# A change to a kernel

A Trainium2 kernel in raw Bass. Each change is traced through the code before it is run; then its result is given, and at the end why.

## The inputs

From the reference program:

~~~python
D_MODEL = 1024
BATCH = 1
SEQ = 512
DEPTH = 2
HEAD_DIM = 64
FOURIER_WIDTH = D_MODEL // 4
FOURIER_CH = HEAD_DIM
N_FOURIER_GROUPS = FOURIER_WIDTH // FOURIER_CH
ATTN_WIDTH = D_MODEL // 2
N_Q_HEADS = ATTN_WIDTH // HEAD_DIM
N_KV_HEADS = 2
KV_WIDTH = N_KV_HEADS * HEAD_DIM
MEM_WIDTH = D_MODEL // 4
N_MEM_HEADS = MEM_WIDTH // HEAD_DIM
N_MEM = 256
MIX_WIDTH = FOURIER_WIDTH + ATTN_WIDTH + MEM_WIDTH
IN_WIDTH = FOURIER_WIDTH + ATTN_WIDTH + 2 * KV_WIDTH + MEM_WIDTH
WINDOW = 128
BLOCK = 128
ROPE_THETA = 10000.0
D_FF = -(-8 * D_MODEL // (3 * 256)) * 256
EPS = 1e-6
NEG_INF = -1e30
D_FF_2 = 2816
NORM_EPS = 1e-6
LRU_WIDTH = 512
LRU_HEADS = 8
LRU_HEAD_DIM = LRU_WIDTH // LRU_HEADS
LRU_CONV_WIDTH = 4
LRU_C = 8.0
MLA_HEADS = 8
QK_NOPE_DIM = 64
QK_ROPE_DIM = 32
V_HEAD_DIM = 64
Q_LORA_RANK = 384
KV_LORA_RANK = 256
Q_BLOCK = 128
CONV_CH = 512
CONV_WIDTH = 31
N_BRANCH = 3
IN_A = 2 * LRU_WIDTH
IN_B = Q_LORA_RANK + KV_LORA_RANK + QK_ROPE_DIM
def setup_inputs(seed=0):
    out = dict(first_inputs(seed))
    for name, value in second_inputs(seed + 1).items():
        if name != "x":
            out[name + "_2"] = value
    return out
def setup_inputs(seed=0):
    import zlib
    import numpy as np
    out = dict(_drawn_inputs(seed))
    spreads = {}
    factors = {'sink': 8.0,
     'ffn1_norm_2': 8.0,
     'mix_norm_2': 4.463,
     'lru_conv_b_2': 2.886,
     'lru_b_gate_2': 25.369,
     'q_norm_2': 8.0,
     'kv_norm_2': 8.0,
     'conv_dw_b_2': 20.977,
     'conv_ln_g_2': 64.0,
     'conv_ln_b_2': 64.0,
     'conv_b_out_2': 47.665,
     'ffn2_norm_2': 8.0,
     'final_norm_2': 21.48,
     'b_in_2': 2.826}
    for name, (base, spread) in spreads.items():
        noise = np.random.default_rng([zlib.crc32(name.encode()), seed]).standard_normal(out[name].shape)
        drawn = base * np.exp(spread * noise) if base else spread * noise
        out[name] = __import__('jax').numpy.asarray(drawn.astype(out[name].dtype))
    for name, factor in factors.items():
        out[name] = (out[name] * factor).astype(out[name].dtype)
    return out
~~~

## The kernel

This version passes the check below. Parts that the changes do not touch are left out, as marked.

~~~python
from contextlib import ExitStack
import numpy as np
import concourse.bass as bass
from concourse import mybir
F32 = mybir.dt.float32
F32R = mybir.dt.float32r
I32 = mybir.dt.int32
ALU = mybir.AluOpType
ACT = mybir.ActivationFunctionType
P = 128
DEPTH = 2
SEQ = 512
# ... lines 13 to 15 left out
MEM = 256
# ... lines 17 to 29 left out
CONV_TAPS = 31
LRU_TAPS = 4
# ... lines 32 to 74 left out
CONSTS = {}
def constants():
# ... lines 77 to 90 left out
    before = np.where(i[None, :] >= i[:, None], 0.0, MASKED)
    add("window", np.concatenate([before, np.zeros((P, P)), causal], axis=1))
    rot = rotate_half(P, HEAD // 2)
    add("rot_q", rot)
# ... lines 95 to 109 left out
class Tally:
# ... lines 111 to 116 left out
    def apart(self, eng):
        if self.turn is not None:
            eng.sem_inc(self.carrier, 1)
    def one(self, name, by=1):
        self.n[name] = self.n.get(name, 0) + by
        return by
    def now(self, name):
        value = self.n.get(name, 0)
        if self.turn is not None and self.per_turn.get(name, 0):
            value = self.turn * self.per_turn[name] + value
        return value
    def next(self, name, by=1):
        self.one(name, by)
        return self.now(name)
    def turns(self, eng, first, end, per_turn, label):
        start = dict(self.n)
        eng.sem_inc(self.carrier, 1)
        with eng.Fori(first, end) as turn:
            self.per_turn = per_turn
            self.turn = turn
            for name, n in per_turn.items():
                self.n[name] = self.n.get(name, 0) - first * n
            shifted = dict(self.n)
            yield turn
            for name in set(self.n):
                made = self.n[name] - shifted.get(name, 0)
                if name in per_turn and made == 0:
                    self.n[name] = start.get(name, 0)
                    continue
                if made != per_turn.get(name, 0):
                    self.wrong.append((label, name, made, self.eng_name))
                self.n[name] = start.get(name, 0) + (end - first) * made
# ... lines 149 to 170 left out
def two_blocks(nc, t, out):
# ... lines 172 to 174 left out
    def place(name, shape, dt=F32, at=None):
        size = 4 * int(np.prod(shape[1:]))
        offset = top[0] if at is None else at
        if at is None:
# ... lines 179 to 202 left out
    rs_b = place("rs_b", [P, SEQ])
# ... lines 204 to 279 left out
    mem_tok = place("mem_tok", [P, MEM // P, D], at=REGION_B)
    memT = place("memT", [P, DC, MEM], at=REGION_B + 8 * KB)
    y_mix = in_b("y_mix", [P, DC, SEQ])
    zfT = in_b("zfT", [P, 2, SEQ])
    qT = in_b("qT", [P, 4, SEQ])
# ... lines 285 to 288 left out
    kmT = in_b("kmT", [P, 2, MEM])
    vmT = in_b("vmT", [P, 2, MEM])
# ... lines 291 to 293 left out
    c1 = {name: in_b("c_" + name, [P, CONSTS[name][1]])
          for name in ("window", "rot_q", "dup0", "rot_k0", "dup1", "rot_k1", "dft_cos", "dft_sin")}
    m_hi = in_b("m_hi", [P, DC, MEM], F32R)
    m_lo = in_b("m_lo", [P, DC, MEM], F32R)
# ... lines 298 to 324 left out
    def window_quads(q, k, v):
        quads = []
        for kv in range(2):
            for b in range(TC):
# ... lines 329 to 335 left out
                quads.append(dict(rows=rows, n=(end - first) * P, vs=vs, sink=4 * kv,
                                  mask=c1["window"][:, (first - b + 1) * P:(end - b + 1) * P],
                                  out=y_mix[:, 2 + 2 * kv:4 + 2 * kv, b * P:(b + 1) * P]))
        return quads
    def memory_quads(q, k, v):
        quads = []
        for pair in range(MEM_HEADS // 2):
            for c in range(2):
# ... lines 344 to 347 left out
                vs = [[v[:, j, h * HEAD:(h + 1) * HEAD] for h in (2 * pair, 2 * pair + 1)] for j in range(MEM // P)]
                quads.append(dict(rows=rows, n=MEM, vs=vs, sink=None, mask=causal[:, 0:MEM],
                                  out=y_mix[:, 6 + pair, 2 * c * P:2 * (c + 1) * P].rearrange("p (t e) -> p t e", t=2)))
        return quads
    def mla_row(r):
        return slice(r * (r + 1) // 2 * P, (r + 1) * (r + 2) // 2 * P)
    stack = ExitStack()
    with stack:
        G = [stack.enter_context(nc.psum_tensor(f"products{i}", [P, 2, SEQ], F32)) for i in range(2)]
        B4, B5, B6, B7 = (stack.enter_context(nc.psum_tensor(f"small{i}", [P, SEQ], F32)) for i in range(4))
        sems = {}
        def sem(name):
            sems[name] = stack.enter_context(nc.semaphore(name))
            return sems[name]
        raw_loaded = [sem("raw_loaded0"), sem("raw_loaded1")]
        hi_ready = sem("hi_ready")
        lo_ready = sem("lo_ready")
        piece_done = sem("piece_done")
        read_out = [sem("read_out0"), sem("read_out1")]
        consts_loaded, x_loaded, rows_zeroed = sem("consts_loaded"), sem("x_loaded"), sem("rows_zeroed")
        rows_loaded, pos_loaded, turned = sem("rows_loaded"), sem("pos_loaded"), sem("turned")
        turn_copied, angle, table = sem("turn_copied"), sem("angle"), sem("table")
        soft_in, soft_exp, setup_done = sem("soft_in"), sem("soft_exp"), sem("setup_done")
        sin_done = sem("sin_done")
        x_ready = sem("x_ready")
        src_ready = sem("src_ready")
        ah_ready, al_ready = sem("ah_ready"), sem("al_ready")
        sq_ready, sq_used = sem("sq_ready"), sem("sq_used")
        totals_ready = sem("totals_ready")
        sum_ready = sem("sum_ready")
        pow_asked, pow_done = sem("pow_asked"), sem("pow_done")
        diag_ready = sem("diag_ready")
        root_asked, root_done = sem("root_asked"), sem("root_done")
        dve_step, act_step, pool_step = sem("dve_step"), sem("act_step"), sem("pool_step")
        silu_ready, h_ready, hh_ready, hl_ready = (sem(n) for n in ("silu_ready", "h_ready", "hh_ready", "hl_ready"))
        half_ready, half_hi, half_lo = sem("half_ready"), sem("half_hi"), sem("half_lo")
        seven_done, part_copied = sem("seven_done"), sem("part_copied")
        sums_ready, form_hi, form_lo = sem("sums_ready"), sem("form_hi"), sem("form_lo")
        c11_ready, c21_ready, c22_ready = sem("c11_ready"), sem("c21_ready"), sem("c22_ready")
        tok_done, stat_ready, y_scaled, z_ready = (sem(n) for n in ("tok_done", "stat_ready", "y_scaled", "z_ready"))
        mem_loaded, c1_loaded, wf_zeroed, wf_loaded, dft_loaded = (
            sem(n) for n in ("mem_loaded", "c1_loaded", "wf_zeroed", "wf_loaded", "dft_loaded"))
        rot_ready, rot_used, rope_ready = sem("rot_ready"), sem("rot_used"), sem("rope_ready")
        swap_ready, swap_copied = sem("swap_ready"), sem("swap_copied")
        four_ready, four_copied = sem("four_ready"), sem("four_copied")
        s_ready, m_ready, e_ready, p_ready = (sem(n) for n in ("s_ready", "m_ready", "e_ready", "p_ready"))
        t_ready, pt_ready, o_ready, o_used = (sem(n) for n in ("t_ready", "pt_ready", "o_ready", "o_used"))
        fill_done, fill_read = sem("fill_done"), sem("fill_read")
        gate_zeroed, gate_loaded = sem("gate_zeroed"), sem("gate_loaded")
        branch_ready = sem("branch_ready")
        bias_done, xa_ready = sem("bias_done"), sem("xa_ready")
        gates_ready, sig_ready, e2_ready, v_ready = (sem(n) for n in ("gates_ready", "sig_ready", "e2_ready", "v_ready"))
        conv_done, mean_ready, centred, ln_ready = (sem(n) for n in ("conv_done", "mean_ready", "centred", "ln_ready"))
        gate_ready, merged_ready = sem("gate_ready"), sem("merged_ready")
        gain_loaded, tok_copied, x_added = sem("gain_loaded"), sem("tok_copied"), sem("x_added")
        final_ready, stored = sem("final_ready"), sem("stored")
        Tally.carrier = sem("wait_carrier")
        row_loads = row_copies(t, rows, columns)
        n_setup_loads = 5
# ... lines 407 to 411 left out
        score_banks = [B4[:], B5[:], B6[:], B7[:]]
        fill_bank, out_bank = G[0][:, 0, :], G[0][:, 1, :]
        window = window_quads(qT, kT, v_tok)
        quads = window + memory_quads(zmT, kmT, vm_tok)
# ... lines 416 to 418 left out
        def turn_bank(n):
            return G[1][:, n % 2, :]
        mix_squares = [tile[:, i, :] for tile, n in ((kT, 2), (qT, 4), (zmT, 2)) for i in range(n)]
# ... lines 422 to 424 left out
        mla_out = [G[0][:, 0, :], G[0][:, 1, :]]
        conv_squares = [glu[:, i, :] for i in range(LC)]
        lru_tanh, lru_square = (lru_tmp[:, 0, :], lru_tmp[:, 1, :]), (lru_tmp[:, 2, :], rs_b[:])
# ... lines 428 to 432 left out
        def token_banks(p):
            return ([G[p][:, 0, :], G[p][:, 1, :], G[1 - p][:, 0, :], G[1 - p][:, 1, :]], [B4[:], B5[:], B6[:], B7[:]])
# ... lines 435 to 437 left out
        def z_bank(pair):
            return G[pair][:, 0, 0:HALF]
        def y_bank(pair):
            return G[pair][:, 1, 0:HALF]
        def w_bank(pair):
            return (B4, B5)[pair][:, 0:HALF]
# ... lines 444 to 451 left out
        def p7_tile(v):
            return rs_b[:, v % 2 * HALF:(v % 2 + 1) * HALF]
# ... lines 454 to 536 left out
        def _(pe):
# ... lines 538 to 543 left out
            def piece(blocks, first=True, last=True, n=SEQ, fresh=None, hooks=None, signals=True, into=0, ends=False,
# ... lines 545 to 547 left out
                if first:
                    pe.wait_ge(read_out[pair], c.next(f"read_out{pair}"))
                order = [(b, k) for b, (_, terms) in enumerate(blocks) for k in range(len(terms))]
                if fresh or pairs is not None:
                    order.sort(key=lambda at: at[1])
                for b, k in order:
# ... lines 554 to 559 left out
                    if pairs is not None and b == 0 and k % 2 == 0:
                        pe.wait_ge(hl_ready, pairs + k // 2 + 1)
                    for q, (w, x) in enumerate(((w_hi, hi), (w_hi, lo), (w_lo, hi))):
                        mm = pe.matmul(G[pair][0:m, into + b, 0:n], w[:, s, at:at + m], x,
# ... lines 564 to 575 left out
            def by_tokens(hi, lo, halves, before, last_stage=False):
                p = c.group % 2
                scaled = c.now("y_scaled")
                for half, (banks, units) in enumerate(zip(token_banks(p), halves)):
                    if half and last_stage:
                        pe.wait_ge(tok_copied, 2 * TC)
                    for u, chunks in enumerate(units):
# ... lines 583 to 587 left out
                        elif not half and not u:
                            order.sort(key=lambda at: at[1] // 2)
                        for n, t in order:
# ... lines 591 to 593 left out
                            for q, (x, w) in enumerate(((hi, w_hi), (lo, w_hi), (hi, w_lo))):
                                mm = pe.matmul(banks[t], x[:, k, t * P:(t + 1) * P], w[:, s, n * SEQ:(n + 1) * SEQ],
# ... lines 596 to 603 left out
                banks = turned_banks(p)
                def turn(i, t):
                    return pe.transpose(banks[i][:, t * P:(t + 1) * P], y_tok[:, t, i * P:(i + 1) * P], ident[:])
# ... lines 607 to 620 left out
            def sum_channels(n=SEQ):
                pe.wait_ge(sq_used, c.now("sq_used"))
                for i in range(n // P):
                    mm = pe.matmul(B7[:, i:i + 1], X[:, 1, i * P:(i + 1) * P], ones[:, 0:1], start=True, stop=True)
                mm.then_inc(sum_ready, 1)
            def sum_groups(totals, columns=B7[:]):
# ... lines 627 to 631 left out
                mm.then_inc(sum_ready, 1)
            def spread_groups(totals, banks):
                for bank, total in zip(banks, totals):
                    pe.wait_ge(diag_ready, c.next("diag_ready"))
                    pe.matmul(bank, ones[:], total, start=True, stop=True).then_inc(sum_ready, 1)
            def spread(n=SEQ):
                pe.wait_ge(diag_ready, c.next("diag_ready"))
                pe.matmul(B7[:, 0:n], ones[:], X[:, 1, 0:n], start=True, stop=True).then_inc(sum_ready, 1)
            def seven():
# ... lines 641 to 643 left out
                for v, name in SEVEN_ORDER:
                    slot, pair = (first_unit + v) % 2, (first_group + v) % 2
                    if name == "P1":
                        w, x, out, starts = "A11", "B11", z_bank(pair), True
                        pe.wait_ge(form_lo, at["form_lo"] + 3 * v + 1)
                        if v < 2:
                            pe.wait_ge(read_out[pair], c.now(f"read_out{pair}") + 1)
                        else:
                            pe.wait_ge(part_copied, at["part_copied"] + COPY_AT[v - 2, "P3"])
                    elif name == "P7":
# ... lines 654 to 657 left out
                    elif name == "P6":
                        w, x, out, starts = "S2", "T2", z_bank(pair), False
                        pe.wait_ge(part_copied, at["part_copied"] + COPY_AT[v, "P1"])
                    elif name == "P4":
# ... lines 662 to 665 left out
                    elif name == "P2":
# ... lines 667 to 669 left out
                    elif name == "P5":
# ... lines 671 to 693 left out
            def x_by_tokens(first):
                for m in range(first, first + 4):
# ... lines 696 to 698 left out
                    for j in range(4):
                        mm = pe.transpose((B4, B5, B6, B7)[m % 4][:, j * P:(j + 1) * P],
# ... lines 701 to 760 left out
            def all_read_out():
                for p in range(2):
                    pe.wait_ge(read_out[p], c.now(f"read_out{p}") + 1)
            pe.wait_ge(consts_loaded, c.next("consts_loaded", 16 * n_setup_loads))
            pe.wait_ge(x_loaded, 16)
            for i in range(DC):
                if i >= 2:
                    pe.wait_ge(turn_copied, i - 1)
                for tc in range(TC):
                    mm = pe.transpose((B4, B5)[i % 2][:, tc * P:(tc + 1) * P], x_tok[:, tc, i * P:(i + 1) * P], ident[:])
                mm.then_inc(turned, 1)
            pe.wait_ge(rows_loaded, c.next("rows_loaded", 16 * len(row_loads)))
            for i in range(DC, DC + n_param_tiles):
                pe.wait_ge(turn_copied, i - 1)
                pe.transpose((B4, B5)[i % 2][:, 0:P], rows[:, i - DC, :], ident[:]).then_inc(turned, 1)
            for l in range(DEPTH):
# ... lines 777 to 791 left out
                def evicted(pair):
                    pe.wait_ge(read_out[pair], c.now(f"read_out{pair}") + 1)
                def keys(j):
                    for bank, name in ((B4, f"dup{j}"), (B5, f"rot_k{j}")):
                        if j:
                            pe.wait_ge(rot_used, c.next("rot_used"))
                        pe.matmul(bank[:], c1[name][:], zkv[:, 0, :], start=True, stop=True).then_inc(rot_ready, 1)
                first_pair = c.group % 2
                def first_keys():
                    pe.wait_ge(c1_loaded, c.next("c1_loaded", 16 * len(c1)))
                    pe.wait_ge(read_out[first_pair], c.now(f"read_out{first_pair}"))
                    keys(0)
                    pe.wait_ge(swap_copied, c.now("swap_copied"))
                    for j in range(TC):
                        mm = pe.transpose(B6[:, j * P:(j + 1) * P], zkv[:, 1, j * P:(j + 1) * P], ident[:])
                    mm.then_inc(swap_ready, 1)
                def during_queries():
                    c.one("sq_used", DC)
                    sum_channels(MEM)
                    keys(1)
                    pe.wait_ge(swap_copied, c.next("swap_copied"))
                    pe.wait_ge(wf_loaded, c.next("wf_loaded", 32))
                    for j in range(2):
                        for i, name in enumerate(("dft_cos", "dft_sin")):
# ... lines 816 to 834 stand in the diff
                            take_unit()
                        if c.fills:
                            pe.wait_ge(fill_read, c.next("fill_read"))
                        c.fills += 1
                    s = (c.unit - 1) % 2
                    for k in range(part * DC // parts, (part + 1) * DC // parts):
                        for q, (w, x) in enumerate(((w_hi, hi), (w_hi, lo), (w_lo, hi))):
                            mm = pe.matmul(fill_bank[:, 0:n], w[:, s, (k * 2 + b) * P:(k * 2 + b + 1) * P], x[:, k, :],
                                           start=k == 0 and q == 0, stop=k == DC - 1 and q == 2)
                    if part == parts - 1:
                        mm.then_inc(fill_done, 1)
                def fourier_tile(tc):
                    if tc:
                        pe.wait_ge(four_copied, c.next("four_copied"))
                    for j in range(2):
                        mm = pe.matmul(fill_bank[:, j * 2 * P:(j + 1) * 2 * P], zfT[:, j, tc * P:(tc + 1) * P],
                                       mf[:, j, :, :], start=True, stop=True)
                    mm.then_inc(four_ready, 1)
                def fourier_rows(j, part):
                    if part == 0:
                        pe.wait_ge(four_copied, c.next("four_copied"))
                        if j == 0:
                            pe.wait_ge(dft_loaded, c.next("dft_loaded", 16))
                    for tc in range(part * TC // 2, (part + 1) * TC // 2):
# ... lines 859 to 864 left out
                def fill(i, part):
                    if i < 4:
                        fill_tile(a_hi, a_lo, i % 2, part)
                    elif i < 6:
                        if i == 4 and part == 0:
                            pe.wait_ge(al_ready, c.next("al_ready", DC))
                        fill_tile(m_hi, m_lo, part, 0, parts=1, n=MEM)
                    elif i == 6 and part == 0:
# ... lines 873 to 877 left out
                    elif i == 6:
                        pe.wait_ge(swap_copied, c.next("swap_copied"))
                        pe.wait_ge(four_copied, c.next("four_copied"))
                        fourier_tile(0)
                    elif i == 7:
                        fourier_tile(1 + part)
                    elif i == 8 and part == 0:
                        fourier_tile(3)
                    elif i in (9, 10):
                        fourier_rows(i - 9, part)
                    elif i == len(quads) and part == 0:
                        pe.wait_ge(four_copied, c.next("four_copied"))
                        sum_groups([mix_squares[chunks[0]] for chunks in GROUPS[:2]], columns=fill_bank)
                n_turned = 0
                for i in range(len(quads) + 1):
                    if i < len(quads):
                        qd = quads[i]
# ... lines 895 to 905 left out
                    if i:
                        qd = quads[i - 1]
# ... lines 908 to 939 left out
                spread_groups(totals[:2], (B4[:], B5[:]))
# ... lines 941 to 949 left out
            for l in range(DEPTH):
# ... lines 951 to 964 left out
                for i in range(LC):
# ... lines 966 to 968 left out
                    for j in range(2):
                        pe.matmul((B4, B5, B6, B7)[i % 2 * 2 + j][:], gate_w[:, i, j, :], xa[:, i, :],
# ... lines 971 to 981 left out
                spread_groups(totals, (B4[:], B5[:]))
# ... lines 983 to 987 left out
                pe.matmul(B5[0:QK, :], rot96[0:QK, :], craw[0:QK, 5, :], start=True, stop=True).then_inc(rot_ready, 1)
                all_read_out()
                for h in range(MLA_HEADS):
                    if h >= 2:
                        pe.wait_ge(swap_copied, c.next("swap_copied"))
                    for j in range(TC):
                        mm = pe.transpose((B6, B7)[h % 2][:, j * P:(j + 1) * P], kv_head[:, h, j * P:(j + 1) * P], ident[:])
# ... lines 995 to 997 left out
                def rotated(heads):
                    for h in heads:
                        if h >= 1:
                            pe.wait_ge(rot_used, c.next("rot_used"))
                        pe.matmul((B4, B5)[h % 2][0:QK, :], rot96[0:QK, :], q_head[0:QK, h, :], start=True, stop=True).then_inc(rot_ready, 1)
# ... lines 1003 to 1011 left out
                c.one("rot_used", 2)
                pe.wait_ge(swap_copied, c.now("swap_copied"))
                pe.wait_ge(rope_ready, c.next("rope_ready", 2 * MLA_HEADS))
                pe.wait_ge(rot_used, c.now("rot_used"))
# ... lines 1016 to 1023 left out
                for j in range(DC // 2):
                    for b in range(2):
                        take_unit()
                        piece([eight(0), eight(UNIT // 2)])
                        if (j, b) == (DC // 2 - 1, 0):
                            pe.wait_ge(conv_done, c.next("conv_done"))
                            for i in range(LC):
                                mm = pe.matmul(B4[:], ones[:], conv[:, i, :], start=i == 0, stop=i == LC - 1)
                            mm.then_inc(mean_ready, 1)
                    take_unit()
                    for b in range(2):
                        piece([four(b * P, 2 * P, ya_hi, ya_lo), four(UNIT // 2 + b * P, 2 * P, yb_hi, yb_lo)])
                        if (j, b) == (DC // 2 - 1, 0):
                            sum_groups([conv_squares[0]], columns=B5[:])
# ... lines 1038 to 1061 left out
        def _(act):
# ... lines 1063 to 1076 left out
            def group_read():
                p = out_name()
                act.wait_ge(read_out[p], c.next(f"read_out{p}"))
            def group_skipped():
                c.one(f"read_out{out_name()}")
# ... lines 1082 to 1114 left out
            def seven():
# ... lines 1116 to 1166 left out
                for v in range(N_SEVEN + 2):
# ... lines 1168 to 1176 left out
                    elif last:
# ... lines 1178 to 1234 left out
            def by_tokens(halves):
                for half, (banks, units) in enumerate(zip(token_banks(c.group % 2), halves)):
# ... lines 1237 to 1241 left out
                    for t in range(TC):
                        act.wait_ge(tok_done, c.next("tok_done"))
                        act.activation(X[:, t, :], banks[t], ACT.Square,
# ... lines 1245 to 1247 left out
            def last_tokens():
                act.dma_start(final_gain[:], t["final_norm_2"].partition_broadcast(P)).then_inc(gain_loaded, 16)
                for half, units in enumerate(FF_UNITS):
                    for u in range(len(units) - 1):
# ... lines 1252 to 1254 left out
                        for m in {1: range(4), 3: range(4, 2 * TC)}.get(u, ()) if not half else ():
                            act.wait_ge(turned, n_param_tiles + DC + 1 + m)
                            act.activation(out_tok[:, m // 2, m % 2 * SEQ:(m % 2 + 1) * SEQ], (B4, B5, B6, B7)[m % 4][:],
# ... lines 1258 to 1299 left out
                act.dma_start(dst, src).then_inc(rows_loaded, 16)
            def sine(table):
                act.wait_ge(angle, c.next("angle"))
                act.activation(table[:], X[:, 3, :], ACT.Sin).then_inc(sin_done, c.one("sin_done"))
            sine(sinT)
            sine(cosT)
            split_hi()
            split_hi()
            for l in range(DEPTH):
                operand("g_pre_mix", l, late_unit=l > 0)
                unit_done()
                group_skipped()
                for i in range(DC // 2):
                    act.wait_ge(swap_ready, c.next("swap_ready"))
                    act.activation(memT[:, 2 * i:2 * i + 2, :], B6[:], ACT.Copy).then_inc(swap_copied, 1)
                act.wait_ge(swap_copied, c.next("swap_copied", DC // 2))
                c.apart(act)
                for i in range(DC):
                    act.activation(m_hi[:, i, :], memT[:, i, :], ACT.Copy, scale=col("g_mem", l, i)).then_inc(ah_ready, 1)
                    square(memT[:, i, :], MEM)
                unit_done()
                group_skipped()
                act.wait_ge(swap_ready, c.next("swap_ready"))
                act.activation(v_tok[:], B6[:], ACT.Copy).then_inc(swap_copied, 1)
                act.wait_ge(four_ready, c.next("four_ready"))
# ... lines 1325 to 1330 stand in the diff
                    dst = ab[:, c.fouriers, :] if c.fouriers < TC else y_mix[:, c.fouriers - TC, :]
                    act.activation(dst, fill_bank, ACT.Copy).then_inc(four_copied, 1)
                    c.fouriers += 1
                def turn_copy(n):
                    act.wait_ge(t_ready, c.next("t_ready"))
                    act.activation(turned_quad(n), turn_bank(n), ACT.Copy).then_inc(pt_ready, 1)
                c.fouriers, n_turned = 0, 0
                for i in range(len(quads) + 1):
                    if i:
                        turn_copy(n_turned)
                        turn_copy(n_turned + 1)
                    if i == 6:
                        act.wait_ge(swap_ready, c.next("swap_ready"))
                        act.activation(vm_tok[:], fill_bank, ACT.Copy).then_inc(swap_copied, 1)
                    if i in (7, 8):
                        fourier_copy()
                    if i < len(quads):
                        qd = quads[i]
                        act.wait_ge(m_ready, c.next("m_ready"))
                        if qd["sink"] is not None:
                            act.activation(stats[:, 2, 4 * i:4 * i + 4], stats[:, 2, 4 * i:4 * i + 4], ACT.Exp)
                        at = 4 * (i % TC if i >= last_window else i)
                        for r in range(4):
                            tile, s = prob[:, i % 2, r, 0:qd["n"]], at + place_of(r)
                            e = act.activation(tile, tile, ACT.Exp, bias=stats[:, 3, s:s + 1], scale=HEAD ** -0.5,
                                               accum_out=stats[:, 1, s:s + 1])
                        e.then_inc(e_ready, 1)
                    if i and quads[i - 1]["n"] == 3 * P:
                        turn_copy(n_turned + 2)
                    if i:
                        n_turned += quads[i - 1]["n"] // P
# ... lines 1362 to 1367 left out
                    if i == 11:
                        act.wait_ge(four_copied, c.next("four_copied", 3 + TC))
# ... lines 1370 to 1375 left out
                act.wait_ge(o_used, c.next("o_used", len(quads) - last_window))
# ... lines 1377 to 1383 left out
            c.one("o_ready", DEPTH * len(quads))
# ... lines 1385 to 1392 left out
            for l in range(DEPTH):
# ... lines 1394 to 1408 left out
                for i in range(LC):
                    for j, name in enumerate(("b_r", "b_i")):
                        act.wait_ge(gates_ready, c.next("gates_ready"))
                        c.apart(act)
                        act.activation(sig[:, i, j, :], (B4, B5, B6, B7)[i % 2 * 2 + j][:], ACT.Sigmoid,
# ... lines 1414 to 1424 left out
                for j in range(4):
# ... lines 1426 to 1435 left out
                    elif j == 2:
# ... lines 1437 to 1459 left out
                def take_heads(m, tile, first, end, before=None):
                    for h in range(first, end, 2):
# ... lines 1462 to 1465 left out
                        act.activation(tile[0:m, h:h + 2, :], G[p][0:m], ACT.Copy).then_inc(read_out[p], c.one(f"read_out{p}"))
# ... lines 1467 to 1471 left out
                for h in range(MLA_HEADS):
                    act.wait_ge(swap_ready, c.next("swap_ready"))
                    act.activation(v_head[:, :, h * HEAD:(h + 1) * HEAD],
                                   (B6, B7)[h % 2][:].rearrange("p (t e) -> p t e", t=TC)[:, :, HEAD:P], ACT.Copy).then_inc(swap_copied, 1)
# ... lines 1476 to 1532 left out
        def _(dve):
            c = Tally("vector")
            def settled():
                dve.wait_ge(dve_step, c.now("dve_step"))
            def stepped(ins):
                ins.then_inc(dve_step, c.one("dve_step"))
# ... lines 1539 to 1546 left out
            def group():
                p = c.group % 2
                c.group += 1
                return p
            def taken(ins, p):
                ins.then_inc(read_out[p], c.one(f"read_out{p}"))
            def scaled(dst, p, r, n=SEQ, blocks=2):
                taken(dve.tensor_tensor(dst, G[p][:, 0:blocks, 0:n], wide(r[:, 0:n], blocks), ALU.mult), p)
# ... lines 1555 to 1569 left out
            def inverse_rms(dst, d, n=SEQ, meanwhile=None):
                dve.wait_ge(sum_ready, c.next("sum_ready"))
                tiles = n // P
                dve.tensor_scalar(mean_sq[:, 0:tiles], B7[:, 0:tiles], 1.0 / d, EPS, ALU.mult, ALU.add).then_inc(pow_asked, 1)
# ... lines 1574 to 1576 left out
                last.then_inc(diag_ready, 1)
                if meanwhile:
                    meanwhile()
                dve.wait_ge(sum_ready, c.next("sum_ready"))
                stepped(dve.tensor_copy(dst[:, 0:n], B7[:, 0:n]))
# ... lines 1582 to 1605 left out
            def group_means(groups, columns=B7[:], sums=1):
                dve.wait_ge(sum_ready, c.next("sum_ready", sums))
# ... lines 1608 to 1611 left out
            def group_diagonals(groups, squares):
                dve.wait_ge(pow_done, c.next("pow_done"))
                for g, group in enumerate(groups):
# ... lines 1615 to 1617 left out
                    last.then_inc(diag_ready, 1)
            def group_roots(groups, squares, columns=B7[:], meanwhile=None):
# ... lines 1620 to 1623 left out
            def normalised(src, groups, gains, ring, l, banks=(B4, B5, B6), summed=False):
# ... lines 1625 to 1630 left out
                for bank, group, gain in zip(banks, groups, gains):
                    if not summed:
                        dve.wait_ge(sum_ready, c.next("sum_ready"))
# ... lines 1634 to 1643 left out
            def by_tokens(halves, gain, l, next_gain):
# ... lines 1645 to 1665 left out
                banks = turned_banks(p)
                for i in range(DC + 1):
                    if i < DC:
                        dve.wait_ge(z_ready, c.next("z_ready"))
                        dve.scalar_tensor_tensor(xT[:, i, :], banks[i], col(gain, l, i), xT[:, i, :],
# ... lines 1671 to 1716 left out
            def seven(gain, l):
# ... lines 1718 to 1796 left out
                for i in range(N_PLAIN):
# ... lines 1798 to 1817 left out
                    dve.wait_ge(read_out[p], c.now(f"read_out{p}"))
# ... lines 1819 to 1834 left out
                for v in range(N_SEVEN):
# ... lines 1836 to 1847 left out
                    elif v % 2 == 0:
# ... lines 1849 to 1870 left out
            def ffn(gain, l, post, scale, between=None, early=False, next_gain=None, squares=True, last=False):
# ... lines 1872 to 1885 left out
                for i in range(2):
                    for j in range(2):
# ... lines 1888 to 1898 left out
                        taken(dve.scalar_tensor_tensor(x2, G[p][:], scale, x2, ALU.mult, ALU.add), p)
                for p in range(2):
                    dve.wait_ge(read_out[p], c.now(f"read_out{p}"))
# ... lines 1902 to 1998 left out
            dve.memset(tiny[:, 0, :], 0.0).then_inc(read_out[0], c.one("read_out0"))
            dve.memset(tiny[:, 4, :], 0.0).then_inc(read_out[1], c.one("read_out1"))
            for s in range(2):
                dve.memset(raw[:, s, :], 0.0).then_inc(lo_ready, 1)
            for i in range(DC):
                dve.wait_ge(turned, i + 1)
                dve.tensor_copy(xT[:, i, :], (B4, B5)[i % 2][:]).then_inc(turn_copied, 1)
# ... lines 2006 to 2010 left out
            for i in range(DC, DC + n_param_tiles):
                dve.wait_ge(turned, i + 1)
                dve.tensor_copy(params[:, (i - DC) * P:(i - DC + 1) * P], (B4, B5)[i % 2][:, 0:P]).then_inc(turn_copied, 1)
# ... lines 2014 to 2016 left out
            split_lo()
            for l in range(DEPTH):
                begin_sum()
                if l == 0:
                    for i in range(DC):
                        lows_of_x(i, "g_pre_mix", l)
                operand()
                piece()
                split_lo()
                inverse_rms(rs, D)
                scaled(zkv[:], group(), rs)
                begin_sum()
                for i in range(DC):
                    dve.wait_ge(ah_ready, c.next("ah_ready"))
                    dve.scalar_tensor_tensor(m_lo[:, i, :], memT[:, i, :], col("g_mem", l, i), m_hi[:, i, :].bitcast(F32),
                                             ALU.mult, ALU.subtract).then_inc(al_ready, c.one("al_ready"))
                    add_square(MEM)
                piece()
                scaled(qT[:, 0:2, :], group(), rs)
                split_lo()
                def keys(j):
                    dve.wait_ge(rope_ready, c.now("rope_ready"))
                    dve.wait_ge(rot_ready, c.next("rot_ready", 2))
                    dve.tensor_tensor(kT[:, j, :], B4[:], cosT[:], ALU.mult).then_inc(rot_used, c.one("rot_used"))
# ... lines 2041 to 2062 stand in the diff
                                          ALU.add).then_inc(rope_ready, c.one("rope_ready"))
                keys(0)
                dve.wait_ge(sum_ready, c.next("sum_ready"))
                dve.tensor_scalar(mean_sq[:, 0:MEM // P], B7[:, 0:MEM // P], 1.0 / D, EPS, ALU.mult, ALU.add).then_inc(pow_asked, 1)
                keys(1)
                dve.wait_ge(pow_done, c.next("pow_done"))
# ... lines 2069 to 2082 stand in the diff
                           kmT[:, 0, :], kmT[:, 1, :], vmT[:, 0, :], vmT[:, 1, :])[n]
                    width, scales = (SEQ, rs) if n < 4 else (MEM, rs_b)
                    dve.tensor_tensor(dst, fill_bank[:, 0:width], scales[:, 0:width], ALU.mult).then_inc(fill_read, 1)
                def out_evict(n):
                    dve.wait_ge(o_ready, c.next("o_ready"))
                    dve.tensor_copy(quads[n]["out"], out_bank[:, 0:2 * P].rearrange("p (t e) -> p t e", t=2)).then_inc(
                        o_used, c.one("o_used"))
                for i in range(len(quads) + 2):
                    if i < len(quads):
                        qd = quads[i]
# ... lines 2093 to 2098 stand in the diff
                            biggest = stats[:, 0, at + place_of(r):at + place_of(r) + 1]
                            if r < 2:
                                c.apart(dve)
                            stepped(dve.tensor_tensor_reduce(prob[:, i % 2, r, 0:n], score_banks[r][:, 0:n], qd["mask"],
                                                             1.0, -3.0e38, ALU.add, ALU.max, biggest))
                        settled()
                        four = slice(at, at + 4)
                        if qd["sink"] is None:
                            negated = dve.tensor_scalar(stats[:, 3, four], stats[:, 0, four], -HEAD ** -0.5, None, ALU.mult)
                        else:
                            below = minus_sinks[:, bass.ds(l * WINDOW_HEADS + qd["sink"], 4)]
                            stepped(dve.scalar_tensor_tensor(stats[:, 3, four], stats[:, 0, four], -HEAD ** -0.5, below,
                                                             ALU.mult, ALU.min))
                            settled()
# ... lines 2113 to 2122 stand in the diff
                    if i == 12:
                        group_totals(GROUPS[1:2], mix_squares)
                        group_means(GROUPS[:2], fill_bank)
                    if i < len(quads):
                        dve.wait_ge(e_ready, c.next("e_ready"))
                        c.apart(dve)
                        if qd["sink"] is not None:
                            stepped(dve.tensor_tensor(stats[:, 1, four], stats[:, 1, four], stats[:, 2, four], ALU.add))
                            settled()
                        stepped(dve.reciprocal(stats[:, 2, four], stats[:, 1, four]))
                        settled()
                        for r in range(4):
                            tile, s = prob[:, i % 2, r, 0:n], at + place_of(r)
                            scaled_row = dve.tensor_scalar(tile, tile, stats[:, 2, s:s + 1], None, ALU.mult)
                        scaled_row.then_inc(p_ready, c.one("p_ready"))
                    if i in (2, 4, 5, 6):
                        split_lo()
                c.one("t_ready", sum(qd["n"] // P for qd in quads[-2:]))
                dve.wait_ge(t_ready, c.now("t_ready"))
                dve.wait_ge(p_ready, c.now("p_ready"))
                group_diagonals(GROUPS[:2], mix_squares)
                group_totals(GROUPS[2:], mix_squares)
                normalised(y_mix, GROUPS[:1], [("g_grp", 0)], 2, l)
                group_means(GROUPS[2:], sums=2)
                normalised(y_mix, GROUPS[1:2], [("g_grp", 0)], 2, l, banks=(B5,), summed=True)
                group_diagonals(GROUPS[2:], mix_squares)
                normalised(y_mix, GROUPS[2:], [("g_grp", 0)], 2, l, banks=(B6,))
# ... lines 2150 to 2152 left out
            for l in range(DEPTH):
# ... lines 2154 to 2159 left out
                def conv_taps(count):
                    for _ in range(min(count, len(todo))):
                        i, k = todo.pop(0)
                        w = params[:, bass.ds(l * per31 + (at31 + k * LC + i), 1)]
                        late = CONV_TAPS - 1 - k
                        if late == 0:
                            tap = dve.tensor_scalar(conv[:, i, :], glu[:, i, :], w, col("dw_b", l, i), ALU.mult, ALU.add)
                        else:
                            dve.wait_ge(dve_step, c.now("dve_step") - (c.n["dve_step"] - written[i]))
                            tap = dve.scalar_tensor_tensor(conv[:, i, late:], glu[:, i, 0:SEQ - late], w,
                                                           conv[:, i, late:], ALU.mult, ALU.add)
# ... lines 2171 to 2175 left out
                def short_conv(i):
                    at, per = columns["conv4_w"]
                    for k in reversed(range(LRU_TAPS)):
                        w = params[:, bass.ds(l * per + (at + k * LC + i), 1)]
                        late = LRU_TAPS - 1 - k
                        if late == 0:
                            stepped(dve.tensor_scalar(xa[:, i, :], lru_in[:, i, :], w, col("conv4_b", l, i), ALU.mult, ALU.add))
                        else:
                            settled()
                            tap = dve.scalar_tensor_tensor(xa[:, i, late:], lru_in[:, i, 0:SEQ - late], w, xa[:, i, late:],
# ... lines 2186 to 2196 left out
                def skip_pieces(n):
                    for _ in range(n):
                        piece()
                        c.one(f"read_out{group()}")
# ... lines 2201 to 2222 left out
                for j in range(4):
# ... lines 2224 to 2227 left out
                    elif j == 2:
                        scaled(X[:, 2:3, :], p, rs, blocks=1)
                    else:
                        taken(dve.tensor_tensor(X[0:QK, 2, :], G[p][0:QK, 0, :], rs[0:QK, :], ALU.mult), p)
# ... lines 2232 to 2255 left out
                dve.wait_ge(rot_ready, c.next("rot_ready"))
                stepped(dve.tensor_tensor(X[turn, 2, :], B5[turn, :], sinT[turn, :], ALU.mult))
                stepped(dve.tensor_tensor(craw[turn, 5, :], craw[turn, 5, :], cosT[turn, :], ALU.mult))
                settled()
                dve.tensor_tensor(craw[turn, 5, :], craw[turn, 5, :], X[turn, 2, :], ALU.add).then_inc(rot_used, c.one("rot_used"))
                dve.wait_ge(rot_used, c.now("rot_used"))
# ... lines 2262 to 2265 left out
                for first in range(0, MLA_HEADS, 2):
                    dve.wait_ge(rope_ready, c.now("rope_ready"))
                    for h in (first, first + 1):
                        dve.wait_ge(rot_ready, c.next("rot_ready"))
                        dve.tensor_tensor(X[turn, 2 + h % 2, :], (B4, B5)[h % 2][turn, :], sinT[turn, :],
                                          ALU.mult).then_inc(rot_used, c.one("rot_used"))
                        stepped(dve.tensor_tensor(q_head[turn, h, :], q_head[turn, h, :], cosT[turn, :], ALU.mult))
                    dve.wait_ge(rot_used, c.now("rot_used"))
# ... lines 2274 to 2287 left out
                def centre():
# ... lines 2289 to 2291 left out
                    for i in range(LC):
                        less = dve.scalar_tensor_tensor(conv[:, i, :], B4[:], -1.0 / LRU, conv[:, i, :], ALU.mult, ALU.add)
                    less.then_inc(centred, c.one("centred"))
                for j in range(DC // 2):
# ... lines 2296 to 2304 left out
                    for b in range(2):
# ... lines 2306 to 2310 left out
                        taken(dve.tensor_tensor(gates, gates, G[p][:], ALU.mult), p)
                        dve.wait_ge(read_out[p], c.now(f"read_out{p}"))
# ... lines 2313 to 2315 left out
                        if (j, b) == (DC // 2 - 1, 0):
                            group_roots(*every, columns=B5[:])
                    settled()
                for j in range(0, DC // 2, 2):
                    for half in range(2):
# ... lines 2321 to 2324 left out
                        if j == 0 and half == 0:
                            dve.wait_ge(sum_ready, c.next("sum_ready"))
# ... lines 2327 to 2332 left out
                    for half in range(2):
# ... lines 2334 to 2338 left out
                        for b in range(2):
                            done = dve.scalar_tensor_tensor(gates[:, b, :], G[p][:, b, :], col("conv_b_out", l, two.start + b),
                                                            gates[:, b, :], ALU.add, ALU.mult)
                        taken(done, p)
                        if half:
                            split_lo()
                        dve.wait_ge(read_out[p], c.now(f"read_out{p}"))
# ... lines 2346 to 2352 left out
                for j in range(4):
# ... lines 2354 to 2356 left out
                    taken(dve.tensor_tensor(x2, x2, G[p][:], ALU.add), p)
                    split_lo()
                    dve.wait_ge(read_out[p], c.now(f"read_out{p}"))
# ... lines 2360 to 2363 left out
        def _(pool):
# ... lines 2365 to 2378 left out
            for l in range(DEPTH):
# ... lines 2380 to 2383 left out
                for name, tile in c1.items():
# ... lines 2385 to 2392 left out
                inverse_roots(MEM // P)
# ... lines 2394 to 2421 left out
def row_copies(t, rows, columns):
# ... lines 2423 to 2430 left out
    for name, n in counts.items():
        first, step = columns[name]
# ... lines 2433 to 2443 left out
        for l in range(DEPTH):
# ... lines 2445 to 2448 left out
            elif name == "b_kpe":
                dst = dst[:, 0:QK]
                src = t["b_in_2"][l:l + 1, IN_C - QK:IN_C]
            elif name in ("b_r", "b_i"):
# ... lines 2453 to 2481 left out
~~~

## The check

Each version is built for the chip and then run in the instruction-level simulator with its race detector on. The run must end, and the outputs must be finite and agree with the reference within bounds. A version can fail by a data race, a semaphore race, a deadlock, NaN or inf, wrong values, a read of memory that it has not written, or a refusal by the build. The simulator fills memory that was never written with NaN and refuses most reads of bytes that still belong to an earlier tile. The race detector takes semaphore waits and drains, with what follows from them, as order. Queue order serves between TensorE's matmuls and transposes, except in the row-tile case below; on another engine it does not order a compute instruction's write after an earlier compute instruction's read, whatever the distance. It also counts as data races, when nothing orders them, two engines on one PSUM bank and 32-partition quadrant, reads included; two matmuls from different row tiles of one tiling mode into one bank and quadrant; and two Pool instructions in which different Q7 cores both read or both write the same 16 partitions, the cores being counted from each operand's start partition. A wait on an engine's compute instruction covers its earlier compute instructions. Most reads of SBUF or PSUM bytes last written under another tensor's name are refused, padding included.

## Change 1, to the kernel above

~~~diff
--- before.py
+++ after.py
@@ -816,19 +816,20 @@
                             at = (2 * j + i) * P
                             mm = pe.matmul(B6[:, at:at + P], c1[name][:], wf[:, j, :], start=True, stop=True)
                     mm.then_inc(four_ready, 1)
+                    rotated_queries(0)
+                spare = 1 - c.group % 2
+                def rotated_queries(first):
+                    pe.wait_ge(read_out[spare], c.next(f"read_out{spare}"))
+                    for i in range(2):
+                        pe.matmul(G[spare][:, i, :], c1["rot_q"][:], qT[:, first + i, :],
+                                  start=True, stop=True).then_inc(rot_ready, 1)
                 full(hooks={(0, 3): first_keys, (1, 3): during_queries})
                 spread(MEM)
-                evicted((c.group - 2) % 2)
-                for i in range(2):
-                    pe.wait_ge(rot_used, c.next("rot_used"))
-                    pe.matmul((B4, B5)[i][:], c1["rot_q"][:], qT[:, i, :], start=True, stop=True).then_inc(rot_ready, 1)
-                pair = c.group % 2
-                pe.wait_ge(read_out[pair], c.next(f"read_out{pair}"))
-                evicted(1 - pair)
-                for i in range(2, 4):
-                    pe.matmul(G[pair][:, i - 2, :], c1["rot_q"][:], qT[:, i, :], start=True, stop=True).then_inc(rot_ready, 1)
+                evicted(1 - spare)
+                rotated_queries(2)
+                pe.wait_ge(four_copied, c.now("four_copied") + 1)
+                pe.wait_ge(rot_used, c.next("rot_used", 2))
                 c.group += 1
-                c.one("rot_used", 2)
                 def fill_tile(hi, lo, b, part, parts=2, n=SEQ):
                     if part == 0:
                         if b == 0:
@@ -1325,6 +1326,7 @@
                 act.activation(mf[:], B6[:], ACT.Copy).then_inc(four_copied, 1)
                 unit_done()
                 group_skipped()
+                c.one(f"read_out{c.group % 2}")
                 group_skipped()
                 def fourier_copy():
                     act.wait_ge(four_ready, c.next("four_ready"))
@@ -2041,22 +2043,18 @@
                     dve.tensor_tensor(X[:, 2, :], B5[:], sinT[:], ALU.mult).then_inc(rot_used, c.one("rot_used"))
                     dve.wait_ge(rot_used, c.now("rot_used"))
                     dve.tensor_tensor(kT[:, j, :], kT[:, j, :], X[:, 2, :], ALU.add).then_inc(rope_ready, c.one("rope_ready"))
-                def queries(banks, first, done=None):
+                def queries(banks, first, done):
                     dve.wait_ge(rope_ready, c.now("rope_ready"))
                     dve.wait_ge(rot_ready, c.next("rot_ready", 2))
                     for i in range(2):
                         used = dve.tensor_tensor(X[:, 2 + i, :], banks[i], sinT[:], ALU.mult)
-                        if done is None:
-                            used.then_inc(rot_used, c.one("rot_used"))
-                        elif i:
+                        if i:
                             taken(used, done)
                         else:
                             stepped(used)
+                    for i in range(2):
                         stepped(dve.tensor_tensor(qT[:, first + i, :], qT[:, first + i, :], cosT[:], ALU.mult))
-                    if done is None:
-                        dve.wait_ge(rot_used, c.now("rot_used"))
-                    else:
-                        dve.wait_ge(read_out[done], c.now(f"read_out{done}"))
+                    dve.wait_ge(read_out[done], c.now(f"read_out{done}"))
                     settled()
                     for i in range(2):
                         dve.tensor_tensor(qT[:, first + i, :], qT[:, first + i, :], X[:, 2 + i, :],
@@ -2069,14 +2067,15 @@
                 for i in range(MEM // P):
                     last = dve.tensor_scalar(X[:, 1, i * P:(i + 1) * P], ident[:], mean_sq[:, i:i + 1], None, ALU.mult)
                 last.then_inc(diag_ready, 1)
+                late = 1 - c.group % 2
+                queries((G[late][:, 0, :], G[late][:, 1, :]), 0, late)
                 piece()
                 scaled(qT[:, 2:4, :], group(), rs)
                 split_lo()
                 dve.wait_ge(sum_ready, c.next("sum_ready"))
                 stepped(dve.tensor_copy(rs_b[:, 0:MEM], B7[:, 0:MEM]))
                 settled()
-                queries((B4[:], B5[:]), 0)
-                late = group()
+                c.group += 1
                 def fill_evict(n):
                     dve.wait_ge(fill_done, c.next("fill_done"))
                     dst = (zfT[:, 0, :], zfT[:, 1, :], zmT[:, 0, :], zmT[:, 1, :],
@@ -2093,6 +2092,10 @@
                         n, at = qd["n"], 4 * (i % TC if i >= last_window else i)
                         if i >= 2:
                             dve.wait_ge(t_ready, c.next("t_ready", quads[i - 2]["n"] // P))
+                        for n_fill in {1: (0,), 2: (1,), 3: (2,), 4: (3,), 5: (5,), 6: (7,)}.get(i, ()):
+                            fill_evict(n_fill)
+                        if i >= 2:
+                            out_evict(i - 2)
                         for r in (0, 2, 1, 3):
                             if r < 2:
                                 dve.wait_ge(s_ready, c.next("s_ready"))
@@ -2113,10 +2116,10 @@
                             negated = dve.tensor_tensor(stats[:, 2, four], stats[:, 3, four], below, ALU.subtract)
                         negated.then_inc(m_ready, 1)
                     if i == 0:
-                        queries((G[late][:, 0, :], G[late][:, 1, :]), 2, done=late)
-                    if i >= 2:
+                        queries((G[late][:, 0, :], G[late][:, 1, :]), 2, late)
+                    if i >= len(quads):
                         out_evict(i - 2)
-                    for n_fill in {1: (0,), 2: (1,), 3: (2,), 4: (3, 4), 5: (5, 6), 6: (7,)}.get(i, ()):
+                    for n_fill in {4: (4,), 5: (6,)}.get(i, ()):
                         fill_evict(n_fill)
                     if i == 11:
                         group_totals(GROUPS[:1], mix_squares, signals=False)
~~~

### Trace

1. The diff, in order.
 - PE: `rotated_queries(0)` is called at the end of `during_queries`. It writes `G[spare]` and raises `rot_ready` by 2.
 - PE after `full` and `spread(MEM)`: the B4/B5 rotation is removed, with its two `rot_used` waits. In come `evicted(1 - spare)`, `rotated_queries(2)`, a `four_copied` wait and `c.next("rot_used", 2)`. `c.one("rot_used", 2)` goes.
 - ACT: one more counted `read_out`.
 - DVE `queries`: `done` is always given, and the sin products come before the cos products.
 - DVE: `queries(..., 0, late)` moves from after the `rs_b` copy to before the last `piece()`, and reads G instead of B4/B5.
 - DVE loop: most `fill_evict` calls and `out_evict(i - 2)` move ahead of the score reads.

2. Does `spare` name a free pair? Call the groups zkv = g0, qT[0:2] = g0+1, qT[2:4] = g0+2, late = g0+3. The removed `evicted((c.group - 2) % 2)` fits one `full` for g0+2, and the hook keys fit its (block, k) order. Then `spare = 1 - (g0+2) % 2 = (g0+1) % 2`. DVE has c.group = g0+2 when it sets `late = 1 - c.group % 2`, the same pair. The running piece accumulates in the other pair, so the start flag of the rotation clears other banks only. Closes.

3. Is qT[0:2] written when the hook reads it? `pe.wait_ge(read_out[spare], c.next(...))` asks for the eviction of g0+1, which is `scaled(qT[:, 0:2, :], group(), rs)`. For the second call, `evicted(1 - spare)` covers qT[2:4], and `read_out[spare]` one higher covers the `taken(used, done)` of `queries(0)`. `rot_q` is covered by the `c1_loaded` wait in `first_keys`. The function and `spare` are bound before `full` runs. Closes.

4. Do the counts agree? Per layer, spare gains qT[0:2], queries(0) and queries(2). ACT's three skips and the added `c.one` at c.group = g0+3 count the extra release on that pair. `rot_ready` is raised 2, 2, 2, 2 for keys(0), keys(1), queries(0), queries(2), and DVE takes it in that order. `rot_used` is now raised four times by the two `keys`: PE takes two in `keys(1)` and two in the new wait. The removed `c.one` matched increments that are also gone.

5. Does `queries` still order its own accesses? The first sin product is `stepped` and the second raises `read_out`. Both waits, `read_out[done]` and `settled()`, stand before the add into qT. The cos product overwrites qT only after `rot_ready`, raised by the matmuls that read it. X[:, 2] was last read by the key add, and `dve.wait_ge(rope_ready, c.now("rope_ready"))` covers that. Each sin product has one PSUM input. Closes.

6. Can the hook deadlock? DVE raises `diag_ready` before it waits in `queries(0)`. PE's hook waits only for the eviction of qT[0:2] and for keys(0), both earlier on DVE. PE then finishes the piece and `spread`. No cycle.

7. Do the moved evictions stall? At i = 1 DVE wants fill tile 0, and at i = 2 it wants tile 1 and `o_ready` of quad 0. PE makes the products of quad i-1 in its trip i, so quad 0's output belongs to trip 1, before the scores of quad 2. Tiles 4 and 6 are still taken after `m_ready` of trips 4 and 5. Tile 7 is taken at trip 6, and output 11, the last, at trip 13 through `if i >= len(quads)`. The exact places of PE's fill calls are left out; nothing printed makes a cycle.

8. What did the removed DVE order carry? Scores go to `score_banks = [B4[:], B5[:], B6[:], B7[:]]`. Before the change, `queries((B4[:], B5[:]), 0)` followed `dve.tensor_copy(rs_b[:, 0:MEM], B7[:, 0:MEM])`. The rope increment for qT[0:2] therefore came after the B7 read. It also came after `split_lo()`, which plausibly trails ACT's `mf` copy of B6. A wait for rotated queries protected all four banks.

9. Is each bank covered now? B4 and B5: the `rot_used` wait covers the readers in keys(1). B6: the new `four_copied` wait covers `act.activation(mf[:], B6[:], ...)`, and `v_tok`'s copy is covered by `swap_copied` in the hook. B7: `spread(MEM)` writes it, and DVE reads it after `sum_ready`. DVE's order is now queries(0), `scaled(qT[:, 2:4, :])`, `split_lo`, the B7 copy, then the trips.

10. Which wait of PE lies after the B7 copy? `evicted(1 - spare)` is met by `scaled(qT[:, 2:4, :])`, earlier than the copy. `rotated_queries(2)` waits for queries(0), earlier still. `rot_used` is keys(1), earlier. `four_copied` is ACT's. `rope_ready` for quad 0 can be at most the four increments of keys and queries(0), since queries(2) runs after DVE has consumed quad 0's scores. Those four are all before the copy now.

11. Can a left-out line close it? The score lines of PE are left out. Between the copy and the first `s_ready` wait, DVE raises only `dve_step`, through `stepped`, and `apart`'s carrier on the default path of that helper. No printed PE line waits on `dve_step`. A unit wait for the fill leads to `split_lo`, which also precedes the copy. For r = 3 of quad 0, DVE's trip 0 can raise nothing else in between but steps of the first score reads.

12. So a PE write of B7 (quad 0, row 3) stands against a DVE read of B7 in the same bank and quadrants, with no printed order. By the Trainium skill's PSUM page, two engines on one bank and quadrant collide and must be ordered by a semaphore. If the write lands first, `rs_b` would also take wrong numbers, but the detector meets the missing order first.

13. Forecast: the counts, the pair choice and the moved evictions hold. The lost order on B7 is a data race between the score matmul and the `rs_b` copy, and only an unseen wait could remove it.

Verdict before the run: it fails with a data race (chance of passing: 23 in 100).

### Result

The version failed with a data race.

~~~text
PsumBankConflict: PSUM bank conflict (core 0): DVE READ(small3) and the earlier PE WRITE(small3) both use PSUM bank 7, partitions 0-31, and nothing orders them: the earlier instruction is PE instruction #225 and engine DVE is only synchronized with PE instructions through #219.
Prior Instruction I-1455 :  PE Matmult out=[dt.float32@small3_set:[[512, 128], [1, 256]]] in=[dt.float32@kT_102_set+65536:[[1024, 64], [1, 256]], dt.float32@qT_100_set+131584:[[2048, 64], [1, 128]]] start_tensor_calc=True stop_tensor_calc=True tile_size=(64, 128) tile_position=(64, 0)  update:S[s_ready]++1
Current Instruction I-26556 : DVE TensorCopy wait:S[sum_ready]>=4 out=[dt.float32@rs_b_68_set:[[512, 128], [1, 256]]] in=[dt.float32@small3_set:[[512, 128], [1, 256]]]  update:S[dve_step]++1
~~~

## Trying a fix

Steps 10 to 12 found this fault: `small3` is B7, the PE Matmult is a score product at `tile_position=(64, 0)`, and the DVE TensorCopy waiting for `sum_ready` 4 fills `rs_b`. The copy must precede `scaled(qT[:, 2:4, :], group(), rs)`, whose `read_out` PE already awaits in `evicted(1 - spare)`.

~~~diff
--- before.py
+++ after.py
@@ -2071,8 +2071,8 @@
                 queries((G[late][:, 0, :], G[late][:, 1, :]), 0, late)
                 piece()
+                dve.wait_ge(sum_ready, c.next("sum_ready"))
+                stepped(dve.tensor_copy(rs_b[:, 0:MEM], B7[:, 0:MEM]))
                 scaled(qT[:, 2:4, :], group(), rs)
                 split_lo()
-                dve.wait_ge(sum_ready, c.next("sum_ready"))
-                stepped(dve.tensor_copy(rs_b[:, 0:MEM], B7[:, 0:MEM]))
                 settled()
                 c.group += 1
~~~

The `read_out` of `scaled` now also covers the earlier B7 copy, so every later score matmul follows it. PE issues `spread(MEM)` before `evicted(1 - spare)` and needs only `diag_ready`, raised before `queries(0)`, so the earlier wait should make no cycle. No count changes, and `settled()` still precedes every use of `rs_b`. The remaining risk is a second fault in the moved evictions, whose PE lines are partly left out. Chance of passing: 85 in 100.

The patched version passed the check.

The run confirms that B7's read now precedes what PE awaits; the patched version was not run on a chip. The patch cures the race with an existing semaphore and keeps the whole change. It adds some order: `scaled(qT[:, 2:4, :], group(), rs)`, and the `read_out` it raises, now come after `spread(MEM)` and the B7 copy. The words "must precede" above are too strong: any wait of PE ahead of the scores that can be met only after the copy would order the two.

## Why change 1 failed

The deciding rule is stated by the message and by the Trainium skill's PSUM page: two engines on one bank and quadrant must be ordered, as by a semaphore wait. Before change 1, the `rope_ready` increments for qT[0:2] followed the copy and so protected B7; that PE's score wait takes them is likely, its lines being left out. A chip could be harmed too: a score landing first replaces the spread scales.

The trace in hindsight. The forecast of a data race was right. Step 10 decided it: no printed PE wait ahead of the scores is met by a step after the B7 copy. The message confirms the pair named in step 12 and settles the doubt of step 11.

Step 6 is false in "PE's hook waits only for the eviction of qT[0:2] and for keys(0)". The hook also waits for `sq_used` through `sum_channels(MEM)`, for `swap_copied` and for `wf_loaded`.

The three skips of ACT in step 4 are the `group_skipped()` calls before the added `c.one`. A fourth call follows it and counts the release by the second `queries`.

Step 11 is wrong about `apart`: `c.apart(dve)` follows the first `s_ready` wait, and it raises the carrier only where `turn` is not None. The conclusion is not changed.

Step 8 guessed that `split_lo()` "plausibly trails" the `mf` copy, and steps 7 and 11 rested partly on left-out PE lines.

To carry over. When a change moves a consumer's step ahead of a PSUM read on the same engine, list which banks that step's semaphore had been releasing, and find for each bank a wait by its next writer that can be met only after the read.
